# A change to a kernel

A Trainium2 kernel in raw Bass. Each change is traced through the code before it is run; then its result is given, and at the end why.

## The inputs

From the reference program:

~~~python
D_MODEL = 1024
BATCH = 1
SEQ = 2048
DEPTH = 1
DEC_BATCH = 8
DEC_SEQ = 16
PAST_LEN = 1024
CHUNK = 64
HEAD_DIM = 64
N_HEADS_A = 8
N_HEADS_B = 8
WIDTH_A = N_HEADS_A * HEAD_DIM
WIDTH_B = N_HEADS_B * HEAD_DIM
MIX_WIDTH = WIDTH_A + WIDTH_B
Q_BLOCK = 128
LEFT_CHUNKS = 8
LEFT_REACH = LEFT_CHUNKS * CHUNK
BAND = LEFT_REACH + CHUNK
REL_CLIP = 128
D_FF = -(-(8 * D_MODEL) // (3 * 256)) * 256
D_IN = 3 * WIDTH_A + N_HEADS_A + 3 * WIDTH_B
EPS = 1e-6
SCALE = HEAD_DIM ** -0.5
kernel_name = "hymba_fox_chunkband_stream_encoder"
_drawn_inputs = setup_inputs
def setup_inputs(seed: int = 0) -> dict:
    key = jax.random.key(seed)
    ks = jax.random.split(key, 20)
    nrm = jax.random.normal
    f32 = jnp.float32
    b_len = min(LEFT_REACH, PAST_LEN)
    gain = lambda k, n: 1.0 + 0.05 * nrm(k, (DEPTH, n), f32)
    return {
        "x_prompt": nrm(ks[0], (BATCH, SEQ, D_MODEL), f32),
        "x_sample": nrm(ks[1], (DEC_BATCH, DEC_SEQ, D_MODEL), f32),
        "cache_a_k": nrm(ks[2], (DEPTH, DEC_BATCH, PAST_LEN, N_HEADS_A, HEAD_DIM), f32),
        "cache_a_v": nrm(ks[3], (DEPTH, DEC_BATCH, PAST_LEN, N_HEADS_A, HEAD_DIM), f32),
        "cache_a_logf": jax.nn.log_sigmoid(4.0 + nrm(ks[4], (DEPTH, DEC_BATCH, PAST_LEN, N_HEADS_A), f32)),
        "cache_b_k": nrm(ks[5], (DEPTH, DEC_BATCH, b_len, N_HEADS_B, HEAD_DIM), f32),
        "cache_b_v": nrm(ks[6], (DEPTH, DEC_BATCH, b_len, N_HEADS_B, HEAD_DIM), f32),
        "norm_mix_pre": gain(ks[7], D_MODEL),
        "w_in": nrm(ks[8], (DEPTH, D_MODEL, D_IN), f32) * D_MODEL ** -0.5,
        "b_forget": 4.0 + 0.5 * nrm(ks[9], (DEPTH, N_HEADS_A), f32),
        "rel_bias": 0.1 * nrm(ks[10], (DEPTH, N_HEADS_B, 2 * REL_CLIP + 1), f32),
        "gain_out_a": gain(ks[11], WIDTH_A),
        "gain_out_b": gain(ks[12], WIDTH_B),
        "w_out": nrm(ks[13], (DEPTH, MIX_WIDTH, D_MODEL), f32) * MIX_WIDTH ** -0.5,
        "norm_mix_post": gain(ks[14], D_MODEL),
        "norm_ffn_pre": gain(ks[15], D_MODEL),
        "w_gate": nrm(ks[16], (DEPTH, D_MODEL, D_FF), f32) * D_MODEL ** -0.5,
        "w_up": nrm(ks[17], (DEPTH, D_MODEL, D_FF), f32) * D_MODEL ** -0.5,
        "w_down": nrm(ks[18], (DEPTH, D_FF, D_MODEL), f32) * D_FF ** -0.5,
        "norm_ffn_post": gain(ks[19], D_MODEL),
    }
def setup_inputs(seed=0):
    import zlib
    import numpy as np
    out = dict(_drawn_inputs(seed))
    spreads = {}
    factors = {}
    for name, (base, spread) in spreads.items():
        noise = np.random.default_rng([zlib.crc32(name.encode()), seed]).standard_normal(out[name].shape)
        drawn = base * np.exp(spread * noise) if base else spread * noise
        out[name] = __import__('jax').numpy.asarray(drawn.astype(out[name].dtype))
    for name, factor in factors.items():
        out[name] = (out[name] * factor).astype(out[name].dtype)
    return out
~~~

## The kernel

This version passes the check below. Parts that the changes do not touch are left out, as marked.

~~~python
import concourse.bass as bass
from concourse import mybir
from collections import namedtuple
from contextlib import ExitStack
F32 = mybir.dt.float32
F32R = mybir.dt.float32r
ALU = mybir.AluOpType
ACT = mybir.ActivationFunctionType
AX = mybir.AxisListType
ds = bass.ds
P = 128
D = 1024
KD = D // P
SEQ = 2048
NB, NQ = 8, 16
PAST_A, PAST_B = 1024, 512
TOK = SEQ + NB * NQ
NT = TOK // P
H, HD = 8, 64
GW = H * HD
FF = 2816
NJ = FF // P
# ... lines 23 to 58 left out
def front(nc, t, keep, neg_c):
# ... lines 60 to 66 left out
    L = PAST_A + NQ
# ... lines 68 to 81 left out
    with ExitStack() as ctx:
# ... lines 83 to 114 left out
        cs = shared[0:NB * H, 1344:1344 + L]
# ... lines 116 to 134 left out
        with nc.Block() as block:
            @block.sync
            def _(sp):
# ... lines 138 to 160 left out
                def tables():
# ... lines 162 to 164 left out
                    sp.dma_start(cs[:, 0:PAST_A], t["cache_logf"]).then_inc(s_cs, 16)
# ... lines 166 to 178 left out
                def new_lf():
                    sp.wait_ge(s_lfs, 16 * NR)
                    for b in range(NB):
                        sp.dma_start(cs[b * H:(b + 1) * H, PAST_A:], t["lfT"][:, SEQ + b * NQ:SEQ + (b + 1) * NQ]).then_inc(s_sm, 16)
# ... lines 183 to 228 left out
            def _(pool):
# ... lines 230 to 240 left out
                nc.gpsimd.tensor_tensor(wf[:], wf[:], gain[:, :, None].to_broadcast([P, KD, H]), ALU.mult).then_inc(s_wg, 1)
# ... lines 242 to 310 left out
            def _(act):
# ... lines 312 to 318 left out
                def x_high(c):
# ... lines 320 to 325 left out
                    nc.scalar.activation(sq, xr[c % NX], ACT.Square).then_inc(s_sq, 1)
# ... lines 327 to 380 left out
            def _(dve):
                def low(q, k0=0, k1=KD):
                    if q >= NS:
                        return
                    for k in range(k0, k1):
                        dve.wait_ge(s_hi, q * KD + k + 1)
                        last = nc.vector.scalar_tensor_tensor(lo[q % 2][:, k, 0:CW], raw[:, k, :], gain[:, k:k + 1],
                                                              f32(hi[q % 2][:, k, 0:CW]), ALU.mult, ALU.subtract)
                    if k1 == KD:
                        last.then_inc(s_lo, 1)
                def x_low(c):
# ... lines 392 to 399 left out
                    nc.vector.tensor_reduce(red[c % 2][:], sq.rearrange("p k t -> p t k"), AX.X, ALU.add).then_inc(s_red, 1)
                def forget():
# ... lines 402 to 408 left out
                    step(nc.vector.tensor_tensor(fz.rearrange("p (c h) -> p c h", h=H), fcol[:],
                                                 bf[:, None, :].to_broadcast([P, NT, H]), ALU.add))
                    step(nc.vector.scalar_tensor_tensor(fe, fz, -1.0, fz, ALU.mult, ALU.min))
                    dve.wait_ge(s_act, 1)
                    step(nc.vector.tensor_scalar(fw, fe, 1.0, None, ALU.add))
                    step(nc.vector.tensor_scalar(fd, fw, -1.0, -1.0, ALU.add, ALU.mult))
                    step(nc.vector.tensor_tensor(fd, fd, fe, ALU.add))
# ... lines 416 to 418 left out
                    dve.drain()
                    step(nc.vector.tensor_tensor(fd, fd, fw, ALU.mult))
                    step(nc.vector.tensor_tensor(lf, lf, fd, ALU.add))
                    step(nc.vector.tensor_tensor(lf, fz, lf, ALU.subtract))
                    dve.drain().then_inc(s_st, 1)
                def scan(r):
# ... lines 425 to 429 left out
                    nc.vector.tensor_tensor_scan(ncp, nlf, nlf, 0.0 if r == 0 else carry[:, 0:1], ALU.add, ALU.bypass).then_inc(s_scan, 1)
                    dve.wait_ge(s_scan, r + 1)
                def caches():
# ... lines 433 to 435 left out
                    nc.vector.tensor_tensor_scan(css, cs, cs, 0.0, ALU.add, ALU.bypass).then_inc(s_css, 1)
                    dve.wait_ge(s_css, 1)
                    nc.vector.tensor_scalar(css, css, -1.0, None, ALU.mult).then_inc(s_css, 1)
                def z_out(q, i):
# ... lines 440 to 445 left out
                    nc.vector.tensor_tensor(zo[n % NZO][:, :w], pz[b][:, :w], rb[:, t0:t0 + w], ALU.mult).then_inc(s_ze, 1)
# ... lines 447 to 459 left out
                def diagonal(c):
# ... lines 461 to 465 left out
                    nc.vector.tensor_scalar(red[c % 2][:], eye[:], rcol[:, c:c + 1], None, ALU.mult).then_inc(s_dg, 1)
# ... lines 467 to 528 left out
def attend_order():
    out = []
    for n in range(-2, NJOB):
# ... lines 532 to 534 left out
        done = 0
        for x in range(parts):
            upto = -(-len(scored) * (x + 1) // parts)
            out += turned[x:x + 1]
            out += scored[done:upto]
            done = upto
# ... lines 541 to 553 left out
def attend(nc, t, keep, neg_c, recips):
# ... lines 555 to 577 left out
    with ExitStack() as ctx:
# ... lines 579 to 604 left out
        S = [[m.ps(f"s{e}{u}", [P, 512]) for u in range(2)] for e in range(2)]
# ... lines 606 to 623 left out
        (s_pool, s_mk, s_hi, s_lo, s_sc, s_bi, s_ex, s_tr, s_ca, s_cd, s_pv, s_ot, s_to, s_rc, s_ev, s_es, s_st, s_rd, s_far, s_near, s_brel) = (
# ... lines 625 to 648 left out
        def evicted(eng, n):
# ... lines 650 to 652 left out
            else:
                eng.wait_ge(s_ev, n + 1 - streams)
# ... lines 655 to 662 left out
        def pieces(s):
            L = stream_keys(s) * P
            return [(c, 512) for c in range(0, L, 512)] + [(L, NQ)]
        with nc.Block() as block:
            @block.sync
            def _(sp):
# ... lines 669 to 703 left out
                def load_keys(s):
                    band, b = divmod(s, NB)
                    keys = t["cache_bk"] if band else t["cache_ak"]
                    for h in range(stream_keys(s) // 4):
# ... lines 708 to 710 left out
                        else:
                            ps, ph = HALVES[x - 2]
                            sp.wait_ge(s_sc, S0[STREAM_AT[ps]] + ph + 1)
# ... lines 714 to 795 left out
            def _(pool):
# ... lines 797 to 804 left out
                def masked(n):
# ... lines 806 to 823 left out
                    nc.gpsimd.tensor_tensor(out[:, :, w - P:], bb[u][:, :, i * P:(i + 1) * P],
                                            mask[:, None, :].to_broadcast([P, 2, P]), ALU.add).then_inc(s_mk, 1)
# ... lines 826 to 852 left out
                def split(x):
                    p, c = x // 8, CHUNKS[x % 8]
                    u = p % 2
                    cs = slice((c % 4) * 512, (c % 4 + 1) * 512)
# ... lines 857 to 859 left out
                    if p >= 2:
                        pool.wait_ge(s_sc, S0[PAIR_AT[p - 1]])
                    if c >= 4:
                        nc.gpsimd.tensor_scalar(part[:], part[:], SCALE, None, ALU.mult).then_inc(s_psc, 1)
                        pool.wait_ge(s_psc, 4 * (p - 1) + x % 8 // 2 + 1)
                    nc.gpsimd.tensor_copy(high[u][:, cs], part[:]).then_inc(s_phi, 1)
                    pool.wait_ge(s_phi, x - 7)
                    nc.gpsimd.tensor_tensor(low[u][:, cs], part[:], f32(high[u][:, cs]), ALU.subtract).then_inc(s_plo, 1)
# ... lines 868 to 870 left out
                for n in range(NJOB):
# ... lines 872 to 875 left out
                    if n + 3 in STREAM_AT and JOBS[n + 3][1] < NB:
# ... lines 877 to 879 left out
                        nc.gpsimd.tensor_tensor(bt[s % 2][:, PAST_A:], bt[s % 2][:, PAST_A:], late[:], ALU.add).then_inc(s_late, 1)
# ... lines 881 to 885 left out
            def _(pe):
                def stream_score(n, g):
# ... lines 888 to 903 left out
                    last.then_inc(s_sc, 1)
                def score(n, g):
# ... lines 906 to 914 left out
                    q = slice(i * P, (i + 1) * P)
# ... lines 916 to 921 left out
                    for x, (a, b) in enumerate(((qh, kh), (qh, kl), (ql, kh))):
                        for e in range(2):
                            r = slice(64 * e, 64 * e + 64)
                            last = nc.tensor.matmul(S[e][k % 2][:, :w], a[u][r, q], b[u][r, c0:c0 + w], start=(x == 0),
                                                    stop=(x == 2), skip_group_check=True)
                    last.then_inc(s_sc, 1)
# ... lines 928 to 930 left out
                def stream_turn(n, g):
# ... lines 932 to 934 left out
                    for y, a in enumerate(job_groups(n)[g]):
                        to = (4 * (y % 2) + y // 2) * 64
                        w = NQ if a == stream_keys(s) else P
                        for x in range(2):
                            r = slice(64 * x, 64 * x + 64)
                            last = nc.tensor.transpose(pt[x][0:w, to:to + 64], sx[n % NSX][r, 0, a * P:a * P + w], eye[r, r])
                    last.then_inc(s_tr, 1)
                def turn(n, g):
# ... lines 943 to 950 left out
                    for e in range(2):
                        if g == 0:
                            pe.wait_ge(s_ex, E0[n] + e + 1)
                        for j, kt in enumerate(tiles):
                            c = (kt - t0) * P
                            for x in range(2):
                                r = slice(64 * x, 64 * x + 64)
# ... lines 958 to 960 left out
                def stream_values(n, g):
# ... lines 962 to 964 left out
                    for y, a in enumerate(job_groups(n)[g]):
# ... lines 966 to 970 left out
                        for c in range(CH):
                            cs = slice(32 * c, 32 * c + 32)
                            vals = vnew[:, c * P:(c + 1) * P] if a == nk else vr[h % 2][:, a % 4, c * P:(c + 1) * P]
                            last = nc.tensor.matmul(po[n % 2][cs, 0:P], pts[G % NPT][:, y % 2, y // 2, cs], vals, start=(a == 0),
                                                    stop=(a == nk), skip_group_check=True)
                    last.then_inc(s_pv, 1)
                def values(n, g):
# ... lines 978 to 991 left out
                    for j, kt in enumerate(groups[g]):
                        for e in range(2):
                            r = slice(64 * e, 64 * e + 64)
# ... lines 995 to 1030 left out
            def _(act):
                def split_high(x):
                    p, c = x // 8, CHUNKS[x % 8]
                    u = p % 2
                    cs = slice((c % 4) * 512, (c % 4 + 1) * 512)
                    act.wait_ge(s_raw[x % NRAW], 16 * (x // NRAW + 1))
                    if c < 4:
                        nc.scalar.activation(kh[u][:, cs], raw[x % NRAW][:], ACT.Copy).then_inc(s_hi, 1)
                    else:
                        nc.scalar.activation(qh[u][:, cs], raw[x % NRAW][:], ACT.Copy, scale=SCALE).then_inc(s_hi, 1)
                def exps(n, e):
# ... lines 1042 to 1056 left out
                    nc.scalar.activation(sx[n % NSX][:, e, :w], sx[n % NSX][:, e, :w], ACT.Exp, bias=nm[n % NSX][:, e:e + 1],
                                         scale=-1.0, accum_out=total).then_inc(s_ex, 1)
# ... lines 1059 to 1084 left out
            def _(dve):
                def split_low(x):
                    p, c = x // 8, CHUNKS[x % 8]
                    u = p % 2
                    cs = slice((c % 4) * 512, (c % 4 + 1) * 512)
                    dve.wait_ge(s_hi, x + 1)
                    if c < 4:
                        nc.vector.tensor_tensor(kl[u][:, cs], raw[x % NRAW][:], f32(kh[u][:, cs]), ALU.subtract).then_inc(s_lo, 1)
                    else:
                        nc.vector.scalar_tensor_tensor(ql[u][:, cs], raw[x % NRAW][:], SCALE, f32(qh[u][:, cs]), ALU.mult,
                                                       ALU.subtract).then_inc(s_lo, 1)
                def stream_consts():
# ... lines 1097 to 1099 left out
                    nc.vector.tensor_tensor_scan(seen[:], fold[:], fold[:], 0.0, ALU.add, ALU.bypass)
                    mv = mine[:].rearrange("p (r d) -> p r d", r=2)
                    ov = own.rearrange("p (c r d) -> p c r d", c=CH, r=2)
                    nc.vector.tensor_tensor(mv, ov[:, 0], ov[:, 1], ALU.add)
                    dve.drain()
                    for c in range(CH):
                        cs = slice(32 * c, 32 * c + 32)
                        nc.vector.tensor_copy(fc[cs, c, 0:NQ], fold[cs, :])
                    nc.vector.tensor_scalar(late[:, 1:NQ], seen[:, 0:NQ - 1], NEG, None, ALU.mult)
                    nc.vector.tensor_tensor(mv, mv, ov[:, 2], ALU.add)
                    dve.drain()
                    nc.vector.tensor_tensor(mv, mv, ov[:, 3], ALU.add)
                    dve.drain().then_inc(s_dc, 1)
                def stream_pad():
# ... lines 1114 to 1117 left out
                    dve.drain().then_inc(s_pad, 1)
                    dve.wait_ge(s_pad, 1)
                def block_queries(s):
# ... lines 1121 to 1123 left out
                    if s >= 2:
                        dve.wait_ge(s_sc, S0[STREAM_AT[s - 2] + 1])
                    for r in range(2):
                        half = slice(64 * r, 64 * r + 64)
                        last = nc.vector.tensor_scalar(qb[s % 2][half, :, r * NQ:(r + 1) * NQ],
                                                       qr[band][half, :, b * NQ:(b + 1) * NQ], SCALE, None, ALU.mult)
                    dve.drain().then_inc(s_qb, 1)
                def stream_biased(n, g):
# ... lines 1132 to 1134 left out
                    dve.wait_ge(s_sc, k + 1)
# ... lines 1136 to 1145 left out
                    nc.vector.tensor_tensor_reduce(sx[n % NSX][:, 0, c0:c0 + w], S[0][k % 2][:, :w], bias, -1.0,
                                                   3.0e38 if g == 0 else low, ALU.add, ALU.min, low).then_inc(s_bi, 2)
                def biased(n, g):
# ... lines 1149 to 1158 left out
                    dve.wait_ge(s_sc, k + 1)
# ... lines 1160 to 1171 left out
                    for e in range(2):
# ... lines 1173 to 1182 left out
                        nc.vector.tensor_tensor_reduce(sx[n % NSX][:, e, c:c + w], S[e][k % 2][:, :w], bias, -1.0,
                                                       3.0e38 if g == 0 else low, ALU.add, ALU.min, low).then_inc(s_bi, 1)
# ... lines 1185 to 1194 left out
                def stream_outward(n):
# ... lines 1196 to 1201 left out
                    nc.vector.scalar_tensor_tensor(ot[:], po[n % 2][:, 0:P], rc[:], mine[:], ALU.mult, ALU.mult).then_inc(s_ot, 1)
                def evict(n):
# ... lines 1204 to 1209 left out
                    nc.vector.tensor_copy(os_[n % NOS][:], po[n % 2][:, 0:P]).then_inc(s_ev, 1)
# ... lines 1211 to 1284 left out
AT_WH, AT_WL, AT_SUMS = (0, 28672), (10240, 38912), 20480
AT_V, AT_RAW, AT_SR, AT_X = 49152, 57344, 65536, 83008
AT_P = AT_X + 14 * XB
# ... lines 1288 to 1290 left out
def mix_out(nc, t, sems, later, ahead, recips, base, bank):
    HALF = 512
# ... lines 1293 to 1311 left out
    ta = [at(f"ta{u}", [P, HALF], F32, AT_RAW + 2048 * u) for u in range(2)]
    x1 = [row(f"x1{u}", (AT_RAW + 4096, AT_WL[1] + 2048, AT_P + 384)[u]) for u in range(3)]
# ... lines 1314 to 1317 left out
    g_post = row("g_post", AT_WH[1] + 8192)
    wr = [x1[0], x1[1], x1[2], y[0]]
    eye = at("eye", [P, P], F32, AT_AO + 4096)
    g_mix, g_ffn, ones, power = tiny("g_mix", KD), tiny("g_ffn", KD), tiny("ones", 2), tiny("power", 2)
    ss, r = ([tiny(f"{n}{u}", 2) for u in range(2)] for n in ("ss", "r"))
    s1, r1, s2, r2 = ([tiny(f"{n}{u}", 1) for u in range(2)] for n in ("s1", "r1", "s2", "r2"))
    (X0, X1), (Y0, Y1), (Z0, Z1), (W0, W1) = bank
    py = [[X0, Y0], [Z0, W0]]
# ... lines 1326 to 1333 left out
    def sync(sp):
# ... lines 1335 to 1361 left out
        for k in range(KD):
# ... lines 1363 to 1365 left out
            if k == 3:
# ... lines 1367 to 1370 left out
                sp.dma_start(g_post[:], t["g_post"].to_broadcast([P, D])).then_inc(s_gains, 16)
        load_o(2)
        load_recips(2)
        def store_x1(x):
            sp.wait_ge(s_x1, x + 1)
            sp.dma_start(t["x1"][x * P:(x + 1) * P, :], x1[x % 3][:]).then_inc(st1[x % 3], 16)
# ... lines 1377 to 1392 left out
    def scalar(act):
# ... lines 1394 to 1398 left out
        def squares(x):
# ... lines 1400 to 1402 left out
            nc.scalar.activation(sq[:].rearrange("p g k t -> p (g k) t"), o[x % 3][:], ACT.Square).then_inc(s_sq, 1)
        def group_a(x, c):
# ... lines 1405 to 1408 left out
            nc.scalar.activation(ta[c][:], py[c][0][:], ACT.Copy, scale=r[x % 2][:, 0:1]).then_inc(s_ta, 1)
        def first_sum(x):
# ... lines 1411 to 1414 left out
            nc.scalar.activation(h[x % 2][:], y[x % 2][:], ACT.Square, accum_out=s1[x % 2][:]).then_inc(s_s1, 1)
        def second_sum(x):
# ... lines 1417 to 1420 left out
            nc.scalar.activation(h[x % 2][:], x1[x % 3][:], ACT.Square, accum_out=s2[x % 2][:]).then_inc(s_s2, 1)
        def hidden(x):
# ... lines 1423 to 1425 left out
            nc.scalar.activation(h[x % 2][:], x1[x % 3][:], ACT.Copy, scale=r2[x % 2][:, 0:1]).then_inc(s_h, 1)
# ... lines 1427 to 1448 left out
    def gpsimd(pool):
# ... lines 1450 to 1456 left out
        def scaled(x):
# ... lines 1458 to 1464 left out
            nc.gpsimd.tensor_tensor(o[x % 3][:], o[x % 3][:], rs[x % 2][:], ALU.mult).then_inc(s_on, 1)
        def rms(x):
# ... lines 1467 to 1470 left out
            nc.gpsimd.tensor_tensor(r[x % 2][:], ss[x % 2][:], power[:], ALU.pow).then_inc(s_r, 1)
# ... lines 1472 to 1494 left out
    def tensor(pe):
# ... lines 1496 to 1509 left out
        def product(x, c, g):
            u = x % 2
            cs = slice(c * HALF, (c + 1) * HALF)
            if x >= 1:
                pe.wait_ge(s_yb if g else s_ta, 2 * (x - 1) + c + 1)
            for k in range(g * HK, (g + 1) * HK):
# ... lines 1516 to 1518 left out
                nc.tensor.matmul(py[c][g][:], oh[u][:, k, :], wh[:, k, cs], start=first, stop=False)
                nc.tensor.matmul(py[c][g][:], oh[u][:, k, :], wl[:, k, cs], start=False, stop=False)
                last = nc.tensor.matmul(py[c][g][:], ol[u][:, k, :], wh[:, k, cs], start=False, stop=end)
# ... lines 1522 to 1536 left out
    def vector(dve):
# ... lines 1538 to 1540 left out
        def group_sum(x):
            dve.wait_ge(s_sq, x + 1)
            nc.vector.tensor_tensor(q1[:], sq[:, :, 0:2, :], sq[:, :, 2:4, :], ALU.add).then_inc(s_q1, 1)
# ... lines 1544 to 1546 left out
            nc.vector.tensor_tensor(q2[x % 2][:], q1[:, :, 0, :], q1[:, :, 1, :], ALU.add).then_inc(s_q2, 1)
        def variance(x):
# ... lines 1549 to 1552 left out
            nc.vector.tensor_scalar(ss[x % 2][:], pq[:, c0:c0 + 4].rearrange("p (g n) -> p g n", g=2)[:, :, 0], 1.0 / GW, EPS,
                                    ALU.mult, ALU.add).then_inc(s_var, 1)
        def group_b(x, c):
# ... lines 1556 to 1559 left out
            nc.vector.scalar_tensor_tensor(y[x % 2][:, c * HALF:(c + 1) * HALF], py[c][1][:], r[x % 2][:, 1:2], ta[c][:],
                                           ALU.mult, ALU.add).then_inc(s_yb, 1)
        def hidden(x):
# ... lines 1563 to 1565 left out
            for c in range(2):
                last = nc.vector.tensor_tensor(ht[x % 2][:, 4 * c:4 * c + 4, :],
                                               ph[c][:].rearrange("p (k t) -> p k t", k=4),
                                               g_ffn[:, 4 * c:4 * c + 4, None].to_broadcast([P, 4, P]), ALU.mult)
            last.then_inc(s_ht, 1)
        def resid(x):
            dve.wait_ge(s_s1, x + 1)
            nc.vector.tensor_scalar(s1[x % 2][:], s1[x % 2][:], 1.0 / D, EPS, ALU.mult, ALU.add).then_inc(s_v1, 1)
        def resid_add(x):
            dve.wait_ge(s_r1, x + 1)
            nc.vector.scalar_tensor_tensor(y[x % 2][:], y[x % 2][:], r1[x % 2][:, 0:1], g_post[:], ALU.mult, ALU.mult).then_inc(s_y1, 1)
# ... lines 1577 to 1581 left out
            nc.vector.tensor_tensor(x1[x % 3][:], y[x % 2][:], xr[x % 3][:], ALU.add).then_inc(s_x1, 1)
        def second(x):
            dve.wait_ge(s_s2, x + 1)
            nc.vector.tensor_scalar(s2[x % 2][:], s2[x % 2][:], 1.0 / D, EPS, ALU.mult, ALU.add).then_inc(s_v2, 1)
        dve.wait_ge(s_g, 16)
        for k in range(KD):
            dve.wait_ge(s_wh, k + 1)
            nc.vector.scalar_tensor_tensor(wl[:, k, :], wr[k % NW][:], g_mix[:, k:k + 1], f32(wh[:, k, :]), ALU.mult,
# ... lines 1590 to 1615 left out
        "h", "w_sums", "h_sums_pool", "h_sums_dve", "h_high", "h_low", "products", "first", "added",
        "silu1", "silu2", "act"))
    return (st, l_w, h0, ht, h3, h6, l0, lt, l3, l6, l_h, s_t, s_sp, s_sd, s_hh, s_hl, s_pr, s_p1, s_add, s_g1, s_g2, s_a), m.sems
def down_sems(m, st_y):
    l_d = [m.sem(f"down_weights{u}") for u in range(8)]
    s_first = m.sem("first_high")
    s_low = m.sem("a_low_pool")
    l_x = [m.sem(f"x1{u}") for u in range(2)]
    (l_a, s_g, s_wh, s_wl, s_used, s_ah, s_al, s_y, s_ev, s_ss, s_vv, s_rr, s_sc, s_out, s_pw) = (m.sem(n) for n in (
        "act_in", "gain", "down_high", "down_low", "down_used", "a_high", "a_low", "down_products", "evicted", "squares", "var", "rms",
        "scaled", "out", "power"))
    return (l_d, s_first, s_low, l_x, st_y, l_a, s_g, s_wh, s_wl, s_used, s_ah, s_al, s_y, s_ev, s_ss, s_vv, s_rr, s_sc, s_out, s_pw), m.sems
def output_and_ffn(nc, t, mix_sem, up, down, ahead, recips):
    HK = KD // 2
    WM = max(w for _, w in TWIN)
    NU = len(TWIN) * NJ
    NX = 7
# ... lines 1633 to 1638 stand in the diff
        arena = Arena(nc, ctx, "ffn", FFN_BYTES)
        at = arena.at
        wr = [ahead.weights, at("wr1", [P, 2, KD, P], F32, AT_RAW)[:]]
        tr = at("tr", [P, 4, HK, P], F32, AT_SUMS)
        wh = [at(f"wh{u}", [P, 5, HK, P], F32R, AT_WH[u]) for u in range(2)]
        wl = [at(f"wl{u}", [P, 5, HK, P], F32R, AT_WL[u]) for u in range(2)]
        vh = at("vh", [P, 2, HK, P], F32R, AT_V)
        vl = at("vl", [P, 2, HK, P], F32R, AT_V + 4096)
        hr = ahead.hidden
        sr = at("sr", [P, 3, HK, WM], F32, AT_SR)
        hh = [at(f"hh{x}", [P, HK, WM], F32R, AT_X + 2 * XB * x) for x in range(NX)]
        hl = [at(f"hl{x}", [P, HK, WM], F32R, AT_X + 2 * XB * x + XB) for x in range(NX)]
        p1, u2, u3, c22, c21, c12, sg = (at(name, [P, WM], F32, AT_P + 1472 * k) for k, name in enumerate((
            "p1", "u2", "u3", "c22", "c21", "c12", "sg")))
        ao = [at(f"ao{u}", [P, 2 * WM], F32, AT_AO + 8 * WM * u) for u in range(2)]
        bank = [[m.ps(f"{b}{u}", [P, 512]) for u in range(2)] for b in "xyzw"]
        X, Y, Z, W = bank
        mix = mix_out(nc, t, mix_sem, up[-1] + down[-1], ahead, recips, arena.base, bank)
        (st, l_w, h0, ht, h3, h6, l0, lt, l3, l6, l_h, s_t, s_sp, s_sd, s_hh, s_hl, s_pr, s_p1, s_add, s_g1, s_g2, s_a) = up[0]
        (l_d, s_first, s_low, l_x, st_y, l_a, s_g, s_wh, s_wl, s_used, s_ah, s_al, s_y, s_ev, s_ss, s_vv, s_rr, s_sc, s_out, s_pw) = down[0]
# ... lines 1659 to 1666 left out
        dh = [at(f"dh{j}", [P, HALF], F32R, down_at(j)) for j in range(NJ)]
        dl = [at(f"dl{j}", [P, HALF], F32R, down_at(j) + 2048) for j in range(NJ)]
# ... lines 1669 to 1671 left out
        ys = at("ys", [P, NT, HALF], F32, down_at(NJ))
        yo = [at(f"yo{u}", [P, HALF], F32, AT_V + 2048 + 2048 * u) for u in range(2)]
        x1 = ahead.resid
        g_post = [at("g_post0", [P, HALF], F32, AT_SUMS + 6144), at("g_post1", [P, HALF], F32, AT_V + 6144)]
        junk = at("junk", [P, HALF], mybir.dt.bfloat16, AT_SR + 16384)
        ss = m.sb("ss", [P, NM])
        vv = m.sb("vv", [P, NT])
        rr = m.sb("rr", [P, NT])
        power = m.sb("power", [P, 1])
        py = [b[0] for b in bank]
# ... lines 1682 to 1701 left out
        with nc.Block() as block:
            @block.sync
            def _(sp):
# ... lines 1705 to 1723 left out
                def down_weights(q):
                    if q >= 2 * NJ:
                        return
                    c, j = divmod(q, NJ)
                    if 4 <= q < 8:
                        sp.wait_ge(s_wl, q - 3)
                    if q >= 12:
                        sp.wait_ge(s_wl, q - NW + 1)
                    sp.dma_start(dr[slot(q)], t["w_dn"][j][:, c * HALF:(c + 1) * HALF]).then_inc(l_d[slot(q)], 16)
                def acts(n):
                    if n >= NM:
                        return
                    sp.wait_ge(s_low, min(n, 2))
                    sp.wait_ge(s_al, n)
                    act_halves(n)
# ... lines 1739 to 1742 left out
                def resid(i):
                    if i >= 2:
                        sp.wait_ge(st_y[i % 2], 16 * (i // 2))
                    sp.dma_start(x1[i % 2], t["x1"][i * P:(i + 1) * P, :]).then_inc(l_x[i % 2], 16)
# ... lines 1747 to 1755 left out
                for n in range(NU):
                    p, j = divmod(n, NJ)
                    weights(n + 2)
                    if n == NU - 8:
                        sp.wait_ge(s_hl, NX * len(TWIN))
                        for v in range(2):
                            sp.wait_ge(st[v], 16 * (NJ // 2))
                        act_halves(0)
                        for q in range(4):
                            down_weights(q)
                    if n == NU - 2:
                        for q in range(4, 8):
                            down_weights(q)
                        for sem in (l6, l3, l0):
                            sp.wait_ge(sem, NU - 1)
                        sp.wait_ge(s_t, 4 * (NU - 1))
# ... lines 1772 to 1789 stand in the diff
                for q in range(NJ, NJ + NW):
                    down_weights(q)
                for u in range(2):
                    sp.wait_ge(st[u], 16 * (NU // 2))
                for n in range(NM):
                    c, i = divmod(n, NT)
                    acts(n + 2)
                    if n == NT - 1:
                        for q in range(NJ + NW, 2 * NJ):
                            down_weights(q)
                        sp.wait_ge(s_wl, 2 * NJ)
                        for u in range(3):
                            sp.wait_ge(mix.st1[u], 16 * len(range(u, NT, 3)))
                        resid(0)
# ... lines 1804 to 1813 stand in the diff
                    if n >= NU:
                        return
                    r = wr[n % 2]
                    b11, b21, b12, b22 = r[:, 0, 0:HK, :], r[:, 0, HK:, :], r[:, 1, 0:HK, :], r[:, 1, HK:, :]
                    after(pool, l_w[n % 2], 16 * (n // 2 + n % 2))
                    if n >= 1:
                        pool.wait_ge(lt, n)
                    nc.gpsimd.tensor_tensor(tr[:, 1], b22, b12, ALU.subtract).then_inc(s_t, 1)
                    pool.wait_ge(s_t, 4 * n + 1)
                    nc.gpsimd.tensor_tensor(tr[:, 0], tr[:, 1], b11, ALU.add).then_inc(s_t, 1)
                    pool.wait_ge(s_t, 4 * n + 2)
                    nc.gpsimd.tensor_tensor(tr[:, 3], b21, tr[:, 0], ALU.subtract).then_inc(s_t, 1)
                    pool.wait_ge(s_t, 4 * n + 3)
                    nc.gpsimd.tensor_tensor(tr[:, 2], b12, b11, ALU.subtract).then_inc(s_t, 1)
                    pool.wait_ge(s_t, 4 * n + 4)
                def h_sum(p, x):
                    w = cols(p)
# ... lines 1831 to 1836 left out
                    out, a, b, op = [(s1, a21, a22, ALU.add), (a21, a11, a21, ALU.subtract), (s2, s1, a11, ALU.subtract),
# ... lines 1838 to 1860 left out
                js = slice(NJ // 2, NJ)
# ... lines 1862 to 1867 left out
                for i in range(NT):
                    pool.wait_ge(s_vv, 2 * i + 2)
                    nc.gpsimd.tensor_tensor(rr[:, i:i + 1], vv[:, i:i + 1], power[:], ALU.pow).then_inc(s_rr, 1)
            @block.tensor
            def _(pe):
# ... lines 1873 to 1912 left out
                        if n == 0:
                            if x < 5 and x != 3:
                                pe.wait_ge((mix.s_ta, mix.s_yb, mix.s_ta, None, mix.s_yb)[x], 2 * NT - (x < 2))
                            if x == 4:
                                turn_h(NT - 1)
                        if n == 1 and x == 0:
                            pe.wait_ge(mix.s_ht, NT)
                        product(n, x)
                pe.wait_ge(s_g1, NU - 1)
                pe.wait_ge(s_add, 5 * (NU - 1))
                for n in range(NM):
                    c, i = divmod(n, NT)
                    u = n % 2
                    out = py[n % NPY][:]
                    pe.wait_ge(s_al, n + 1)
                    if n == 1:
# ... lines 1929 to 1934 stand in the diff
                        if i == 0:
                            pe.wait_ge(s_wl, NJ * c + j + 1)
                        nc.tensor.matmul(out, ah[u][:, j, :], dh[j][:], start=(j == 0), stop=False)
                        nc.tensor.matmul(out, ah[u][:, j, :], dl[j][:], start=False, stop=False)
                        last = nc.tensor.matmul(out, al[u][:, j, :], dh[j][:], start=False, stop=(j == NJ - 1))
                        if n == NT - 1:
                            last.then_inc(s_used, 1)
                        elif j == NJ - 1:
                            last.then_inc(s_y, 1)
            def done(eng, n):
                if n <= NT - 2:
                    eng.wait_ge(s_y, n + 1)
                else:
                    eng.wait_ge(s_used, NJ)
                    if n >= NT:
                        eng.wait_ge(s_y, n)
            @block.scalar
            def _(act):
# ... lines 1953 to 1984 left out
                        act.wait_ge(s_pr, NX * (p * NJ - 1) + x + 1)
                    nc.scalar.activation(hh[x][:, :, :cols(p)], part(p, x), ACT.Copy).then_inc(s_hh, 1)
                def high_w(q):
                    c, j = divmod(q, NJ)
                    act.wait_ge(l_d[slot(q)], landed(q))
                    if c == 0:
                        room(act, j)
                    if c == 1:
                        act.wait_ge(s_used, j + 1)
                    nc.scalar.activation(dh[j][:], dr[slot(q)], ACT.Copy).then_inc(s_wh, 1)
                def high_a(n):
                    if n >= NM:
                        return
                    act.wait_ge(l_a, 32 * n + 32)
                    if n >= 2:
                        done(act, n - 2)
# ... lines 2001 to 2011 stand in the diff
                    act.wait_ge(lt, NU)
                    for x in range(2):
                        js = slice(x * (NJ // 2), (x + 1) * (NJ // 2))
                        nc.scalar.activation(ah[0][:, js], ar[:, js], ACT.Copy).then_inc(s_first, 1)
                group_a, first_sum, second_sum, mix_hidden = mix.scalar(act)
                act.wait_ge(mix.s_ahead, 48)
                high_first(0)
                first_sum(NT - 2)
                group_a(NT - 1, 0)
                second_sum(NT - 2)
                act.wait_ge(mix.s_x1, NT - 1)
                high_sums(0)
                mix_hidden(NT - 2)
                group_a(NT - 1, 1)
                act.wait_ge(mix.s_y, 4 * NT)
                high_h(0, 0)
# ... lines 2028 to 2032 left out
                for n in range(NU):
# ... lines 2034 to 2052 left out
                    if NU - 6 <= n < NU - 2:
                        act.wait_ge(s_hl, NX * len(TWIN))
                        high_w(n - NU + 6)
                    if n == NU - 1:
                        act.wait_ge(l6, NU)
                        for q in range(4, 9):
                            high_w(q)
# ... lines 2060 to 2069 left out
                    nc.scalar.activation(sg[:, :w], X[u][:, :w], ACT.Silu).then_inc(s_g1, 1)
                    if n == 0:
                        high_h(0, 5)
                        high_h(0, 6)
                        act.wait_ge(mix.s_x1, NT)
                        high_first(1)
                        high_sums(1)
                    if n == NU - 1:
                        for q in range(9, 13):
                            high_w(q)
                    high_lower(n + 1)
                    if end:
                        high_h(p + 1, 3)
                        high_h(p + 1, 4)
                        high_h(p + 1, 5)
                    act.wait_ge(s_add, 5 * n + 4)
                    nc.scalar.activation(c21[:, :w], c21[:, :w], ACT.Silu).then_inc(s_g2, 1)
# ... lines 2087 to 2100 stand in the diff
            def _(dve):
                def low_first(n):
                    if n >= NU:
                        return
                    dve.wait_ge(h0, n + 1)
                    nc.vector.tensor_tensor(wl[n % 2][:, 0], wr[n % 2][:, 0, 0:HK, :], f32(wh[n % 2][:, 0]), ALU.subtract).then_inc(l0, 1)
                def low_sums(n):
                    if n >= NU:
                        return
                    dve.wait_ge(ht, n + 1)
                    nc.vector.tensor_tensor(wl[n % 2][:, 1:], tr[:], f32(wh[n % 2][:, 1:]), ALU.subtract).then_inc(lt, 1)
                def low_lower(n):
                    if n >= NU:
                        return
                    dve.wait_ge(h3, n + 1)
                    nc.vector.tensor_tensor(vl[:, 0], wr[n % 2][:, 0, HK:, :], f32(vh[:, 0]), ALU.subtract).then_inc(l3, 1)
                def low_up(n):
                    dve.wait_ge(h6, n + 1)
                    nc.vector.tensor_tensor(vl[:, 1], wr[n % 2][:, 1, HK:, :], f32(vh[:, 1]), ALU.subtract).then_inc(l6, 1)
                def low_h(p, x):
                    if p >= len(TWIN):
                        return
                    w = cols(p)
                    dve.wait_ge(s_hh, NX * p + x + 1)
                    nc.vector.tensor_tensor(hl[x][:, :, :w], part(p, x), f32(hh[x][:, :, :w]), ALU.subtract).then_inc(s_hl, 1)
                def low_w(q):
                    c, j = divmod(q, NJ)
                    dve.wait_ge(s_wh, q + 1)
                    nc.vector.tensor_tensor(dl[j][:], dr[slot(q)], f32(dh[j][:]), ALU.subtract).then_inc(s_wl, 1)
                def low_a(n):
                    if n >= NM:
                        return
                    dve.wait_ge(s_ah, n)
                    nc.vector.tensor_tensor(al[n % 2][:], ar, f32(ah[n % 2][:]), ALU.subtract).then_inc(s_al, 1)
                def evict(n):
                    c, i = divmod(n, NT)
# ... lines 2137 to 2148 stand in the diff
                    dve.wait_ge(s_ss, n + 1)
                    nc.vector.tensor_tensor(vv[:, i:i + 1], ss[:, i:i + 1], ss[:, n:n + 1], ALU.add).then_inc(s_vv, 1)
# ... lines 2151 to 2165 stand in the diff
                group_b, variance, resid, resid_add, second, mix_hidden = mix.vector(dve)
                dve.wait_ge(mix.s_sq, NT)
                dve.wait_ge(mix.s_on, NT)
                dve.wait_ge(mix.s_ahead, 48)
                nc.vector.tensor_tensor(sr[:, 0, :, :w], a21, a22, ALU.add).then_inc(s_sd, 1)
                group_b(NT - 2, 1)
                variance(NT - 1)
                low_first(0)
                resid(NT - 2)
                resid_add(NT - 2)
                group_b(NT - 1, 0)
                second(NT - 2)
                mix_hidden(NT - 3)
                low_sums(0)
                dve.wait_ge(s_sd, 1)
                nc.vector.tensor_tensor(sr[:, 1, :, :w], sr[:, 0, :, :w], a11, ALU.subtract).then_inc(s_sd, 1)
                group_b(NT - 1, 1)
# ... lines 2183 to 2193 left out
                for n in range(NU):
# ... lines 2195 to 2208 left out
                    nc.vector.tensor_tensor(u2[:, :w], p1[:, :w], Y[u][:, :w], ALU.add).then_inc(s_add, 1)
# ... lines 2210 to 2214 left out
                    if n == NU - 1:
                        js = slice(0, NJ // 2)
                        dve.wait_ge(s_first, 1)
                        nc.vector.tensor_tensor(al[0][:, js], ar[:, js], f32(ah[0][:, js]), ALU.subtract).then_inc(s_al, 1)
                        low_w(4)
                    dve.wait_ge(s_pr, NX * n + 3)
                    dve.wait_ge(s_add, 5 * n + 1)
                    nc.vector.tensor_tensor(u3[:, :w], u2[:, :w], Z[u][:, :w], ALU.add).then_inc(s_add, 1)
                    if NU - 6 <= n < NU - 2:
                        low_w(n - NU + 6)
                    if n == NU - 1:
                        for q in range(5, 8):
                            low_w(q)
# ... lines 2228 to 2243 left out
                    nc.vector.tensor_tensor(c22[:, :w], u3[:, :w], W[u][:, :w], ALU.add).then_inc(s_add, 1)
                    low_lower(n + 1)
                    if n == NU - 1:
                        low_w(8)
                        low_w(9)
# ... lines 2249 to 2253 left out
                        dve.wait_ge(s_a, 2 * n)
                    nc.vector.tensor_tensor(c21[:, :w], u2[:, :w], Z[u][:, :w], ALU.add).then_inc(s_add, 1)
                    if n == NU - 1:
                        low_w(10)
                    if end:
                        low_h(p + 1, 5)
                    dve.wait_ge(s_pr, NX * n + 7)
                    nc.vector.tensor_tensor(c12[:, :w], u2[:, :w], W[u][:, :w], ALU.add).then_inc(s_add, 1)
                    if end:
                        low_h(p + 1, 6)
                    dve.wait_ge(s_g1, n + 1)
                    dve.wait_ge(s_add, 5 * n + 5)
                    if n == 0:
                        dve.wait_ge(mix.sth[0], 16 * len(range(0, NT, 2)))
                    if n >= 2:
                        dve.wait_ge(st[u], 16 * (n // 2))
# ... lines 2270 to 2286 stand in the diff
                        finish(n - NT)
def encoder(nc, t):
    neg_c = nc.dram_tensor("mid_neg_c", (H, SEQ), F32, kind="Internal").ap()
    recips = nc.dram_tensor("mid_recips", (2 * H * QB, P), F32, kind="Internal").ap()
    with ExitStack() as late:
        fresh = Mem(nc, None, "mix", late)
        mix = mix_sems(fresh)
        st_y = [fresh.sem(f"y_stored{u}") for u in range(2)]
        with ExitStack() as keep:
            front(nc, t, keep, neg_c)
            attend(nc, t, keep, neg_c, recips)
        up, down = up_sems(Mem(nc, None, "up", late)), down_sems(Mem(nc, None, "down", late), st_y)
        ahead = Ahead(nc, late)
        output_and_ffn(nc, t, mix, up, down, ahead, recips)
_SCRATCH = {"fT": (H, TOK), "csum": (NB * H, PAST_A + NQ), "skew": (H, P, 3 * P), "skew2": (H, NQ, PAST_B + 2 * NQ),
            "mixT": (D, TOK), "x1": (TOK, D), "hT": (P, KD, TOK)}
_OUTPUTS = {"y": (TOK, D), "zT": (4 * GW, TOK), "v": (TOK, 2 * GW), "lfT": (H, TOK)}
def kernel(**inputs):
    import numpy as np
    import concourse.bacc as bacc
# ... lines 2307 to 2320 left out
    data = {
# ... lines 2322 to 2335 left out
        "g_post": lay(a["norm_mix_post"]),
# ... lines 2337 to 2358 left out
~~~

## The check

Each version is built for the chip and then run in the instruction-level simulator with its race detector on. The run must end, and the outputs must be finite and agree with the reference within bounds. A version can fail by a data race, a semaphore race, a deadlock, NaN or inf, wrong values, a read of memory that it has not written, or a refusal by the build. The simulator fills memory that was never written with NaN and refuses most reads of bytes that still belong to an earlier tile.

## Change 1, to the kernel above

~~~diff
--- before.py
+++ after.py
@@ -1633,6 +1633,7 @@
     HALF = 512
     NM = 2 * NT
     NPY = 4
+    LATE_W = 16
     act_t = nc.dram_tensor("mid_act", (P, NJ, TOK), F32, kind="Internal").ap()
     with ExitStack() as ctx:
         m = Mem(nc, ctx, "ffn", None)
@@ -1772,18 +1773,16 @@
                         for q in range(8, 12):
                             down_weights(q)
                     if n == NU - 1:
-                        for q in range(12, 16):
+                        for q in range(12, 18):
                             down_weights(q)
-                        for q in range(16, 18):
+                        acts(1)
+                        for q in range(18, NJ):
                             down_weights(q)
                     if j == 2 and p + 1 < len(TWIN):
                         for u in range(2):
                             sp.wait_ge(mix.sth[u], 16 * len(range(u, NT, 2)))
                         hidden(p + 1)
                     store(n)
-                acts(1)
-                for q in range(18, NJ):
-                    down_weights(q)
                 up_done(sp)
                 for c in range(2):
                     sp.dma_start(g_post[c][:], t["g_fpost"][:, c * HALF:(c + 1) * HALF].to_broadcast([P, HALF])).then_inc(s_g, 16)
@@ -1804,10 +1803,16 @@
                     if c == 1:
                         if i + 1 < NT:
                             resid(i + 1)
-                        sp.wait_ge(s_out, i + 1)
-                        sp.dma_start(t["y"][i * P:(i + 1) * P, :], x1[i % 2]).then_inc(st_y[i % 2], 16)
+                        if i < NT - 1:
+                            sp.wait_ge(s_sc, 2 * i + 2)
+                            sp.dma_start(t["y"][i * P:(i + 1) * P, :], x1[i % 2]).then_inc(st_y[i % 2], 16)
+                            continue
+                        for x in range(2):
+                            cs = slice(x * HALF, (x + 1) * HALF)
+                            sp.wait_ge(s_sc, 2 * i + 1 + x)
+                            sp.dma_start(t["y"][i * P:(i + 1) * P, cs], x1[i % 2][:, cs]).then_inc(st_y[i % 2], 16)
                 for u in range(2):
-                    sp.wait_ge(st_y[u], 16 * len(range(u, NT, 2)))
+                    sp.wait_ge(st_y[u], 16 * (len(range(u, NT, 2)) + (u == (NT - 1) % 2)))
             @block.gpsimd
             def _(pool):
                 def w_sums(n):
@@ -1929,6 +1934,7 @@
                         pe.wait_ge(s_low, 2)
                     if n >= NPY:
                         pe.wait_ge(s_ev, n - NPY + 1)
+                        pe.wait_ge(s_ss, n - NPY + 1)
                     for j in range(NJ):
                         if n == 0 and j == NJ // 2:
                             pe.wait_ge(s_low, 1)
@@ -2001,11 +2007,10 @@
                     nc.scalar.activation(ah[n % 2][:], ar, ACT.Copy).then_inc(s_ah, 1)
                 def squares(n):
                     c, i = divmod(n, NT)
-                    act.wait_ge(s_ev, n + 1)
+                    done(act, n)
                     if n >= 1:
                         act.wait_ge(s_ss, n)
-                    y = ys[:, i, :] if c == 0 else yo[i % 2][:]
-                    nc.scalar.activation(junk[:], y, ACT.Square, accum_out=ss[:, n:n + 1]).then_inc(s_ss, 1)
+                    nc.scalar.activation(junk[:], py[n % NPY][:], ACT.Square, accum_out=ss[:, n:n + 1]).then_inc(s_ss, 1)
                 def first_act():
                     act.wait_ge(l_a, 32)
                     act.wait_ge(s_pr, NX * (NU - 1))
@@ -2087,14 +2092,19 @@
                     if end:
                         high_h(p + 1, 6)
                 up_done(act)
-                for j in range(13, NJ):
+                for j in range(13, 18):
                     high_w(j)
                 high_a(1)
+                for j in range(18, NJ):
+                    high_w(j)
                 for n in range(NM):
-                    if n >= 1:
+                    if n >= 1 and n != NT:
                         high_a(n + 1)
                     if n == NT - 1:
-                        for q in range(NJ, 2 * NJ):
+                        for q in range(NJ, NJ + LATE_W):
+                            high_w(q)
+                        high_a(NT + 1)
+                        for q in range(NJ + LATE_W, 2 * NJ):
                             high_w(q)
                     squares(n)
             @block.vector
@@ -2137,12 +2147,11 @@
                     done(dve, n)
                     if c == 1 and i >= 2:
                         dve.wait_ge(s_sc, 2 * (i - 1))
-                        dve.wait_ge(s_ss, n - 1)
                     if n == 0:
                         for v in range(2):
                             dve.wait_ge(st[v], 16 * (NU // 2))
                     y = ys[:, i, :] if c == 0 else yo[i % 2][:]
-                    nc.vector.tensor_copy(y, py[n % NPY][:]).then_inc(s_ev, 1)
+                    nc.vector.tensor_tensor(y, py[n % NPY][:], g_post[c][:], ALU.mult).then_inc(s_ev, 1)
                 def finish(i):
                     n = NT + i
                     u = i % 2
@@ -2151,15 +2160,12 @@
                     dve.wait_ge(s_vv, 2 * i + 1)
                     nc.vector.tensor_scalar(vv[:, i:i + 1], vv[:, i:i + 1], 1.0 / D, EPS, ALU.mult, ALU.add).then_inc(s_vv, 1)
                     dve.wait_ge(s_rr, i + 1)
-                    nc.vector.scalar_tensor_tensor(ys[:, i, :], ys[:, i, :], rr[:, i:i + 1], g_post[0][:], ALU.mult,
-                                                   ALU.mult).then_inc(s_sc, 1)
-                    nc.vector.scalar_tensor_tensor(yo[u][:], yo[u][:], rr[:, i:i + 1], g_post[1][:], ALU.mult,
-                                                   ALU.mult).then_inc(s_sc, 1)
-                    dve.wait_ge(s_sc, 2 * i + 2)
                     dve.wait_ge(l_x[u], 16 * (i // 2 + 1))
-                    nc.vector.tensor_tensor(x1[u][:, 0:HALF], x1[u][:, 0:HALF], ys[:, i, :], ALU.add)
-                    nc.vector.tensor_tensor(x1[u][:, HALF:], x1[u][:, HALF:], yo[u][:], ALU.add)
-                    nc.vector.drain().then_inc(s_out, 1)
+                    nc.vector.scalar_tensor_tensor(x1[u][:, 0:HALF], ys[:, i, :], rr[:, i:i + 1], x1[u][:, 0:HALF], ALU.mult,
+                                                   ALU.add).then_inc(s_sc, 1)
+                    dve.wait_ge(s_ev, n + 1)
+                    nc.vector.scalar_tensor_tensor(x1[u][:, HALF:], yo[u][:], rr[:, i:i + 1], x1[u][:, HALF:], ALU.mult,
+                                                   ALU.add).then_inc(s_sc, 1)
                 w = cols(0)
                 a11, a12 = hr[:, 0:HK, 0:w], hr[:, HK:, 0:w]
                 a21, a22 = hr[:, 0:HK, w:2 * w], hr[:, HK:, w:2 * w]
@@ -2270,17 +2276,22 @@
                     nc.vector.tensor_tensor(ao[u][:, 0:w], sg[:, :w], c12[:, :w], ALU.mult).then_inc(s_a, 1)
                     dve.wait_ge(s_g2, n + 1)
                     nc.vector.tensor_tensor(ao[u][:, w:2 * w], c21[:, :w], c22[:, :w], ALU.mult).then_inc(s_a, 1)
-                for j in range(11, NJ):
+                for j in range(11, 18):
                     low_w(j)
                 js = slice(0, NJ // 2)
                 dve.wait_ge(s_ah, 1)
                 nc.vector.tensor_tensor(al[1][:, js], ar[:, js], f32(ah[1][:, js]), ALU.subtract).then_inc(s_al, 1)
+                for j in range(18, NJ):
+                    low_w(j)
                 dve.wait_ge(s_g, 32)
                 for n in range(NM):
-                    if n >= 1:
+                    if n >= 1 and n != NT:
                         low_a(n + 1)
                     if n == NT - 1:
-                        for q in range(NJ, 2 * NJ):
+                        for q in range(NJ, NJ + LATE_W):
+                            low_w(q)
+                        low_a(NT + 1)
+                        for q in range(NJ + LATE_W, 2 * NJ):
                             low_w(q)
                     evict(n)
                     if n >= NT:
~~~

### Trace

1. The diff, hunk by hunk.
 - `LATE_W = 16` is a new constant.
 - Sync, up loop: at `n == NU - 1`, `acts(1)` and weights 18..21 move ahead of `store(n)`.
 - Sync, output: `s_out` is replaced by `s_sc`. The last row block is stored in two halves, and the final `st_y` count is raised.
 - PE: a wait on `s_ss` is added before reuse of `py[n % NPY]`.
 - ACT `squares`: it reads `py` instead of `ys`/`yo`, after `done(act, n)`.
 - ACT order: `high_a(1)` moves between weights 17 and 18, and `high_a(NT + 1)` between weights 37 and 38.
 - DVE `evict`: it multiplies by `g_post[c]` and drops its `s_ss` wait.
 - DVE `finish`: two fused operations go straight into `x1`, with a new `s_ev` wait. The drain is gone.
 - DVE order: the same moves as on ACT.

2. Constants: NT = 17, NM = 34, NJ = 22, NPY = 4. `l_d` has 8 semaphores. The waits `q - 3` for q = 4..7 and `q - NW + 1` from 12 fit NW = 8.

3. Can the moved `acts(1)` read activations that are not stored? `act_halves(0)` already needs `st[v]` at `16 * (NJ // 2)`, which is every store of window 0. `WM` is 364 (1456 bytes) and window 0 has 724 tokens, so tokens 128..255 lie inside it. The old block in `ar` is protected by `s_al` >= 1 and `s_low` >= 1, both inside `acts(1)`. The wait travels with the load.

4. Can delaying `store(NU - 1)` close a cycle? `down_weights(17)` waits `s_wl` >= 10, and 21 waits `s_wl` >= 14, which is `low_w(13)`. That runs after the DVE loop and needs `high_w(13)`, which follows `up_done(act)`. DVE at n = 65 needs `st[1]` at 16 * 32, and those stores were issued earlier. The body of `up_done` is left out. Sync still waits `st[u]` separately after calling it, and DVE does so in `evict(0)`, so the printed lines show no dependence on the last store.

5. Do the reordered early chains meet? Sync issues 12..17, `acts(1)`, 18..21. ACT converts 13..17, runs `high_a(1)` (`l_a` >= 64), then 18..21. DVE runs 11..17, waits `s_ah` >= 1, then 18..21. The three orders match. PE waits `s_wl` per j, and the counts are still produced in the order of q.

6. The late chain at n = 16.
 - `high_a(17)` and `low_a(17)` bring `s_al` to 18, which releases `acts(18)`.
 - Sync then issues weights 30 and up, with 30 waiting `s_wl` >= 23.
 - ACT converts 22..37 behind `s_used`, then runs `high_a(18)`, which waits `l_a` >= 608 and `done(act, 16)`, that is `s_used` >= 22.
 - PE group 16 needs `s_al` 17, `s_ev` 13 and `s_ss` 13, all earlier. It reads no late weight.
 - `low_a(18)` waits `s_ah` >= 18, so neither `ah[0]` nor `al[0]` is overwritten under group 16.
 - At n = 17 the guard `n != NT` skips the repeat. At n = 18, `high_a(19)` uses `acts(19)`, released by `s_al` >= 19.
 This chain makes progress.

7. PE reuse: group 4 rewrites `py[0]` after `s_ev` >= 1 and `s_ss` >= 1; group 20 after 17 and 17; group 33 after 30 and 30. Each count names the group four earlier. `squares(16)` and `evict(16)` precede group 20's need and do not depend on it.

8. `squares(17)`: `done` asks `s_used` >= 22 and `s_y` >= 17. Group 16 adds nothing to `s_y`, so 17 is reached exactly by group 17. The input is the raw product, as before, so the variance is unchanged.

9. Do `evict(n)` and `squares(n)` collide? Both wait for `done`, then read the same bank of `py[n % NPY]`, one on VectorE and one on ScalarE. Nothing orders them. The Trainium skill's PSUM page says that such concurrent reads of one bank and quadrant raise `PSUM_COLLISION` on silicon, reads against reads included. The removed `act.wait_ge(s_ev, n + 1)` used to separate ACT from this read. On a chip this is a fault. In the check, neither access writes the bank, so no ordering of the two changes a value. Whether the race detector treats two reads as a bank conflict is not shown. The point stays open.

10. Gain: DVE holds `dve.wait_ge(s_g, 32)` before the loop, so both `g_post` halves are present before `evict(0)`. The new operation has one PSUM input and one SBUF input; the PSUM page allows VectorE one PSUM tensor input.

11. `yo` reuse: `evict` at i >= 2 waits `s_sc` >= 2(i - 1), the second operation of `finish(i - 2)`. `squares` no longer reads `yo` or `ys`, so the dropped `s_ss` wait has no reader left to guard.

12. `finish` without the drain: the vector page says the engine's own DRAIN does not make a same-engine read-after-write safe. `yo` is covered by the new `dve.wait_ge(s_ev, n + 1)`. `ys[:, i]` was written 17 groups earlier, and group n started only after `s_ev` >= n - 3, which `done(dve, n)` passes on to DVE. `x1` is behind `l_x`, and `rr` behind `s_rr`. The algebra is (y·g)·r + x1, equal to the old form up to rounding.

13. Stores: block i waits `s_sc` >= 2i + 2. At i = 16 the halves wait 33 and 34. `st_y[0]` receives 8 + 2 = 10 increments of 16, and the final wait is 16 * (9 + 1). `st_y[1]` receives 8. `resid(16)` waits `st_y[0]` >= 128, met by blocks 0 to 14. Both halves in flight are covered by one wait for the full total.

14. Weighing: buffers, counts and queue orders all close. The riskiest new access is ACT's `py[n % NPY][:]` beside DVE's read. Reuse of that bank is closed by `pe.wait_ge(s_ss, n - NPY + 1)`, while the two reads stay unordered, a hazard on silicon. If the detector counts concurrent reads as a bank conflict, the failure is B, and it would be met first. Since neither of them writes, a pass is somewhat more likely.

Verdict before the run: it passes the check (chance of passing: 60 in 100).

### Result

The version failed with a data race.

~~~text
PsumBankConflict: PSUM bank conflict (core 0): DVE READ(ffn_x0) and the earlier Activation READ(ffn_x0) both use PSUM bank 0, partitions 0-31, and nothing orders them: the earlier instruction is Activation instruction #1476 and engine DVE is only synchronized with Activation instructions through #1475.
Prior Instruction I-34470 : ACT Activation wait:S[down_down_products]>=1 out=[dt.bfloat16@ffn_junk_20999_set:[[512, 128], [1, 512]], dt.float32@ffn_ss_set:[[34, 128], [1, 1]]] in=[dt.float32@ffn_x0_set:[[512, 128], [1, 512]], 0, 1, 0] func=ActivationFunctionType.Square  update:S[down_squares]++1
Current Instruction I-37413 : DVE TensorTensor wait:S[up_a_stored1]>=528 out=[dt.float32@ffn_ys_20994_set:[[8704, 128], [1, 512]]] in=[dt.float32@ffn_x0_set:[[512, 128], [1, 512]], dt.float32@ffn_g_post0_20997_set:[[512, 128], [1, 512]]] op=AluOpType.mult  update:S[down_evicted]++1
~~~

## Trying a fix

Step 9 found it: the message's Activation READ is `squares(0)` and its DVE READ is `evict(0)`, both on `ffn_x0`, bank 0. The repair must order the pair; since `finish` already needs both, `squares` waits for `s_ev` >= n + 1 and keeps its `py` input.

~~~diff
--- before.py
+++ after.py
@@ -2009,4 +2009,5 @@
                     c, i = divmod(n, NT)
                     done(act, n)
+                    act.wait_ge(s_ev, n + 1)
                     if n >= 1:
                         act.wait_ge(s_ss, n)
~~~

Each ACT read now follows the DVE read of its bank, and PE reuses the bank only after both counts. No cycle appears: `evict(16)` needs all `high_w` and `high_a(18)`, which precede `squares(16)`; `finish(0)` needs `squares(17)`, whose `evict(17)` comes earlier on DVE. The run stopped at `evict(0)`, so the late weight chain, the undrained `finish` and the split store are still untested, but their printed counts close. A pass is likely. Chance of passing: 89 in 100.

The patched version passed the check.

The run confirms that ordering the two reads removes the conflict, and that the late weight chain, the undrained `finish` and the split store pass together; the patched version was not run on a chip. The patch cures the fault. It gives up the square starting before `evict(n)`, keeps the `py` input, and makes `done(act, n)` redundant, since `s_ev` >= n + 1 already follows the products.

## Why change 1 failed

The deciding rule stands in the message and in the Trainium skill's PSUM page: two engines that use one bank and quadrant with nothing ordering them conflict, reads against reads included. In the passing kernel `squares` read `ys` or `yo` in SBUF, so DVE was the only reader of the down products in PSUM. Measured there, ScalarE and VectorE reads overlapping raised `PSUM_COLLISION`, mostly with wrong data, so a chip can meet this fault wherever the two reads overlap. This kernel on a chip: not run.

The trace in hindsight. Step 9 found the pair and left open whether the detector counts two reads. Its sentence "In the check, neither access writes the bank, so no ordering of the two changes a value." is true of the values but beside the point, since the detector reports the unordered pair itself. Step 14 went wrong at "Since neither of them writes, a pass is somewhat more likely." It took the lack of a write as a reason to pass, although step 9 cites the PSUM rule that includes reads against reads.

Step 9's remark on the removed `s_ev` wait holds: that wait ran the square after DVE's read. The new operand made the access to the bank, and the dropped wait left it unordered. The patched version restores the wait and keeps the operand.

Step 7's counts are right, but they order PE's next write behind both reads, not the reads against each other. With the square now behind `evict(n)`, `s_ev` alone says nothing of the later square, which PE's `s_ss` wait covers. The other recounted numbers hold: 608 in step 6, 17 in step 8, and 8 + 2 = 10 in step 13.

To carry over. When an operand moves from an SBUF copy to the PSUM bank behind it, list every TensorE, ScalarE and VectorE access to that bank × quadrant and find the waits, direct or through another engine, that order each pair on different engines, reads against reads included.
